# A change to a kernel

A Trainium2 kernel in Tile. Each change is traced through the code before it is run; then its result is given, and at the end why.

## The inputs

From the reference program:

~~~python
D_MODEL = 2048
BATCH = 1
SEQ = 1024
DEPTH = 1
GMLP_CHUNK = 128
GMLP_GROUPS = 4
GMLP_GROUP_DIM = 128
GMLP_WIDTH = GMLP_GROUPS * GMLP_GROUP_DIM
DN_HEADS = 8
DN_HEAD_DIM = 128
DN_WIDTH = DN_HEADS * DN_HEAD_DIM
DN_CONV = 4
DN_CHUNK = 64
XA_HEADS = 4
XA_HEAD_DIM = 128
XA_WIDTH = XA_HEADS * XA_HEAD_DIM
N_MEM = 256
MIX_WIDTH = GMLP_WIDTH + DN_WIDTH + XA_WIDTH
EPS = 1e-6
SEG_WIDTHS = (GMLP_WIDTH, GMLP_WIDTH, GMLP_WIDTH,
              DN_WIDTH, DN_WIDTH, DN_WIDTH, DN_WIDTH, DN_HEADS, DN_HEADS,
              XA_WIDTH, XA_WIDTH)
IN_WIDTH = sum(SEG_WIDTHS)
SPLIT_POINTS = tuple(sum(SEG_WIDTHS[:i + 1]) for i in range(len(SEG_WIDTHS) - 1))
kernel_name = "hybrid_gmlp_gated_deltanet_memxattn_block"
_drawn_inputs = setup_inputs
def setup_inputs(seed: int = 0) -> dict:
    key = jax.random.key(seed)
    ks = jax.random.split(key, 16)
    f32 = jnp.float32
    nrm = lambda k_, shp: jax.random.normal(k_, shp, f32)
    x = nrm(ks[0], (BATCH, SEQ, D_MODEL))
    mem = nrm(ks[1], (BATCH, N_MEM, D_MODEL))
    ln_g = 1.0 + 0.1 * nrm(ks[2], (DEPTH, D_MODEL))
    w_in = nrm(ks[3], (DEPTH, D_MODEL, IN_WIDTH)) * D_MODEL ** -0.5
    gmlp_ln_g = 1.0 + 0.1 * nrm(ks[4], (DEPTH, GMLP_WIDTH))
    gmlp_ln_b = 0.1 * nrm(ks[5], (DEPTH, GMLP_WIDTH))
    gmlp_ws = nrm(ks[6], (DEPTH, GMLP_GROUPS, GMLP_CHUNK, GMLP_CHUNK)) * GMLP_CHUNK ** -0.5
    gmlp_bs = 1.0 + 0.1 * nrm(ks[7], (DEPTH, GMLP_GROUPS, GMLP_CHUNK))
    conv_w = nrm(ks[8], (DEPTH, DN_CONV, 3 * DN_WIDTH)) * DN_CONV ** -0.5
    dn_a_log = jnp.log(jax.random.uniform(ks[9], (DEPTH, DN_HEADS), f32, minval=1.0, maxval=16.0))
    dt = jnp.exp(jax.random.uniform(ks[10], (DEPTH, DN_HEADS), f32,
                                    minval=math.log(1e-3), maxval=math.log(1e-1)))
    dn_dt_bias = dt + jnp.log(-jnp.expm1(-dt))
    dn_norm_g = 1.0 + 0.1 * nrm(ks[11], (DEPTH, DN_HEAD_DIM))
    mem_norm_g = 1.0 + 0.1 * nrm(ks[12], (DEPTH, D_MODEL))
    w_mem_kv = nrm(ks[13], (DEPTH, D_MODEL, 2 * XA_WIDTH)) * D_MODEL ** -0.5
    w_out = nrm(ks[14], (DEPTH, MIX_WIDTH, D_MODEL)) * MIX_WIDTH ** -0.5
    final_g = 1.0 + 0.1 * nrm(ks[15], (D_MODEL,))
    return {"x": x, "mem": mem, "ln_g": ln_g, "w_in": w_in,
            "gmlp_ln_g": gmlp_ln_g, "gmlp_ln_b": gmlp_ln_b, "gmlp_ws": gmlp_ws, "gmlp_bs": gmlp_bs,
            "conv_w": conv_w, "dn_a_log": dn_a_log, "dn_dt_bias": dn_dt_bias, "dn_norm_g": dn_norm_g,
            "mem_norm_g": mem_norm_g, "w_mem_kv": w_mem_kv, "w_out": w_out, "final_g": final_g}
def setup_inputs(seed=0):
    import zlib
    import numpy as np
    out = dict(_drawn_inputs(seed))
    spreads = {}
    factors = {'gmlp_ln_g': 4.471,
     'gmlp_ln_b': 4.129,
     'gmlp_bs': 3.209,
     'mem_norm_g': 8.0,
     'dn_norm_g': 3.029}
    for name, (base, spread) in spreads.items():
        noise = np.random.default_rng([zlib.crc32(name.encode()), seed]).standard_normal(out[name].shape)
        drawn = base * np.exp(spread * noise) if base else spread * noise
        out[name] = __import__('jax').numpy.asarray(drawn.astype(out[name].dtype))
    for name, factor in factors.items():
        out[name] = (out[name] * factor).astype(out[name].dtype)
    return out
~~~

## The kernel

This version passes the check below.

~~~python
import math
from contextlib import ExitStack
import concourse.bass as bass
import concourse.tile as tile
from concourse import mybir
from concourse.masks import make_identity
from concourse._compat import with_exitstack
F32 = mybir.dt.float32
F32R = mybir.dt.float32r
AF = mybir.ActivationFunctionType
ALU = mybir.AluOpType
AX = mybir.AxisListType
PSUM = bass.MemoryType.PSUM
DRAM = bass.MemoryType.DRAM
P = 128
D = 2048
KT = D // P
NQ = 4
SEQ = 1024
HT = 512
NT = HT // P
NMEM = 256
GW, DW, XW = 512, 1024, 512
NG, NH, NX = 4, 8, 4
EPS = 1e-6
C_U, C_V, C_Z = 0, GW, 2 * GW
C_Q = 3 * GW
C_K = C_Q + DW
C_DV = C_K + DW
C_DZ = C_DV + DW
C_AB = C_DZ + DW
C_CQ = C_AB + 2 * NH
C_CZ = C_CQ + XW
KP = 4
NEG = -1.0e30
GELU_C = math.sqrt(2.0 / math.pi)
@with_exitstack
def kernel_body(
    ctx: ExitStack,
    tc: tile.TileContext,
    x: bass.AP,
    mem: bass.AP,
    ln_g: bass.AP,
    w_in: bass.AP,
    gmlp_ln_g: bass.AP,
    gmlp_ln_b: bass.AP,
    gmlp_ws: bass.AP,
    gmlp_bs: bass.AP,
    conv_w: bass.AP,
    dn_a_log: bass.AP,
    dn_dt_bias: bass.AP,
    dn_norm_g: bass.AP,
    mem_norm_g: bass.AP,
    w_mem_kv: bass.AP,
    w_out: bass.AP,
    final_g: bass.AP,
    out: bass.AP,
):
    nc = tc.nc
    x, mem, w_in, out = x[0], mem[0], w_in[0], out[0]
    w_mem_kv, w_out, conv_w = w_mem_kv[0], w_out[0], conv_w[0]
    cst = ctx.enter_context(tc.tile_pool(name="cst", bufs=1))
    act = ctx.enter_context(tc.tile_pool(name="act", bufs=1))
    wp = ctx.enter_context(tc.tile_pool(name="wp", bufs=1))
    dr = ctx.enter_context(tc.tile_pool(name="dr", bufs=1, space=DRAM))
    uid = [0]
    def T(pool, shape, tag, bufs, dt=F32):
        uid[0] += 1
        return pool.tile(list(shape), dt, name=f"{tag}_{uid[0]}", tag=tag, bufs=bufs)
    def C(shape, name):
        return cst.tile(list(shape), F32, name=name, tag=name)
    def bc(ap, n):
        return ap.unsqueeze(ap.ndim).to_broadcast(list(ap.shape) + [n])
    def rep(ap, n):
        return ap.unsqueeze(1).to_broadcast([ap.shape[0], n, ap.shape[1]])
    V, S, G, PE = nc.vector, nc.scalar, nc.gpsimd, nc.tensor
    pp = ctx.enter_context(tc.tile_pool(name="pp", bufs=1))
    ps = ctx.enter_context(tc.tile_pool(name="ps", bufs=1, space=PSUM))
    def acc():
        return T(ps, [P, HT], "acc", 2)
    def tpb():
        return T(ps, [P, HT], "tp", 2)
    def dnb():
        return T(ps, [P, HT], "dn", 4)
    def load_rows(src, tag):
        xh = [T(pp, [P, 2, HT], tag, 2) for _ in range(2)]
        for c2 in range(2):
            nc.sync.dma_start(
                xh[c2], src[:, c2 * 2 * HT : (c2 + 1) * 2 * HT].rearrange("p (c n) -> p c n", n=HT)
            )
        return xh
    mem_rows = [load_rows(mem[0:P], "inv")]
    rows = C([P, P], "rows")
    nc.sync.dma_start(rows[0:96], conv_w.rearrange("k (c p) -> (k c) p", p=P))
    nc.sync.dma_start(rows[96:112], ln_g[0].rearrange("(c p) -> c p", p=P))
    nc.sync.dma_start(rows[112:128], mem_norm_g[0].rearrange("(c p) -> c p", p=P))
    mem_rows.append(load_rows(mem[P : 2 * P], "gt2"))
    ident = C([P, P], "ident")
    make_identity(nc, ident)
    ones = C([P, P], "ones")
    G.memset(ones, 1.0)
    utri = C([P, P], "utri")
    G.affine_select(out=utri, in_=ones, compare_op=ALU.is_ge, fill=0.0, base=0,
                    pattern=[[1, P]], channel_multiplier=-1)
    mneg = C([P, P], "mneg")
    G.memset(mneg, 0.0)
    G.affine_select(out=mneg, in_=mneg, compare_op=ALU.is_ge, fill=NEG, base=0,
                    pattern=[[1, P]], channel_multiplier=-1)
    mhalf = C([P, 32], "mhalf")
    G.memset(mhalf, -0.5)
    def rsqrt_to(o, a):
        G.tensor_tensor(out=o, in0=a, in1=mhalf[:, : a.shape[1]], op=ALU.pow)
    rows2 = C([9, P], "rows2")
    nc.sync.dma_start(rows2[0:4], gmlp_ln_g[0].rearrange("(c p) -> c p", p=P))
    nc.sync.dma_start(rows2[4:8], gmlp_ln_b[0].rearrange("(c p) -> c p", p=P))
    nc.sync.dma_start(rows2[8:9], dn_norm_g)
    dtb = C([P, NH], "dtb")
    nc.sync.dma_start(dtb, dn_dt_bias[0].partition_broadcast(P))
    nal = C([P, NH], "nal")
    nc.sync.dma_start(nal, dn_a_log[0].partition_broadcast(P))
    S.activation(nal, nal, AF.Exp)
    V.tensor_scalar(nal, nal, -1.0, None, op0=ALU.mult)
    pt = tpb()
    PE.transpose(pt[:, 0:P], rows, ident)
    PE.transpose(pt[:, P : P + 9], rows2, ident[0:9, 0:9])
    cw = C([P, 96], "cw")
    V.tensor_scalar(cw, pt[:, 0:96], 0.5, None, op0=ALU.mult)
    gcol = C([P, 32], "gcol")
    V.tensor_copy(gcol, pt[:, 96:128])
    col2 = C([P, 9], "col2")
    V.tensor_scalar(col2[:, 0:8], pt[:, P : P + 8], 0.25, None, op0=ALU.mult)
    V.tensor_scalar(col2[:, 8:9], pt[:, P + 8 : P + 9], 0.5, None, op0=ALU.mult)
    abf = T(pp, [P, KT, 16], "E", 2)
    nc.sync.dma_start(abf, w_in[:, C_AB : C_AB + 16].rearrange("(k p) c -> p k c", p=P))
    abw = cst.tile([P, KT * 32 + 96], F32R, name="abw", tag="abw")
    V.tensor_scalar(abw[:, KT * 32 :], ident[:, 0:96], 0.0, None, op0=ALU.mult)
    abv = abw[:, 0 : KT * 32].rearrange("p (k c) -> p k c", c=32)
    S.copy(abv[:, :, 0:16], abf)
    V.tensor_tensor(out=abv[:, :, 16:32], in0=abf, in1=abv[:, :, 0:16], op=ALU.subtract)
    halo = C([P, 24, 3], "halo")
    V.memset(halo, 0.0)
    st = [C([P, P], f"st{h}") for h in range(NH)]
    for h in range(NH):
        V.memset(st[h], 0.0)
    mix_d = [dr.tile([KT, P, HT], F32, name=f"mixd{h}", tag=f"mixd{h}") for h in range(2)]
    hT_d = dr.tile([KT, P, HT], F32, name="hTd", tag="hTd")
    later = []
    def split_to(hi, lo, src, eng=None):
        S.copy(hi, src)
        (eng or G).tensor_tensor(out=lo, in0=src, in1=hi, op=ALU.subtract)
    def w_piece(src, eng=None, rawtag=None):
        raw = T(pp, src.shape, *rawtag) if rawtag else T(wp, src.shape, "wraw", 3)
        nc.sync.dma_start(raw, src)
        hi = T(wp, src.shape, "whi", 4, F32R)
        lo = T(wp, src.shape, "wlo", 4, F32R)
        split_to(hi, lo, raw, eng)
        return hi, lo
    def proj(w, c0, rhs, engs=(None,)):
        n = rhs(0)[0].shape[-1]
        a = acc()
        todo = later[:]
        later.clear()
        for kp in range(KT // KP):
            hi, lo = w_piece(
                w[kp * KP * P : (kp + 1) * KP * P, c0 : c0 + P].rearrange("(k p) c -> p k c", p=P),
                engs[kp % len(engs)],
            )
            for kk in range(KP):
                k = kp * KP + kk
                rh, rl = rhs(k)
                PE.matmul(a[:, :n], hi[:, kk], rh, start=k == 0, stop=False)
                PE.matmul(a[:, :n], hi[:, kk], rl, start=False, stop=False)
                PE.matmul(a[:, :n], lo[:, kk], rh, start=False, stop=k == KT - 1)
        for fn in todo:
            fn()
        return a
    def flush():
        while later:
            later.pop(0)()
    def norm_rows(xh):
        xt = [xh[c // 2][:, c % 2] for c in range(4)]
        ss = T(pp, [P, 4], "ss", 4)
        for c in range(4):
            jk = T(pp, [P, HT], "jk", 1)
            S.activation(jk, xt[c], AF.Square, accum_out=ss[:, c : c + 1])
        r = T(pp, [P, 2], "rr", 4)
        V.tensor_reduce(r[:, 0:1], ss, axis=AX.X, op=ALU.add)
        V.tensor_scalar(r[:, 0:1], r[:, 0:1], 1.0 / D, EPS, op0=ALU.mult, op1=ALU.add)
        rsqrt_to(r[:, 1:2], r[:, 0:1])
        for c in range(4):
            V.tensor_scalar(xt[c], xt[c], r[:, 1:2], None, op0=ALU.mult)
        return xt
    def spread(xt, g0, put):
        for q in range(NQ):
            tp = tpb()
            for k in range(4):
                PE.transpose(tp[:, k * P : (k + 1) * P], xt[q][:, k * P : (k + 1) * P], ident)
            hg = T(pp, [P, 4, P], "tn", 3)
            V.tensor_tensor(
                out=hg, in0=tp.rearrange("p (k t) -> p k t", t=P),
                in1=bc(gcol[:, g0 + 4 * q : g0 + 4 * q + 4], P), op=ALU.mult,
            )
            put(q, hg)
    def act_quads(n=HT):
        his = [T(act, [P, 4, HT], "ahi", 4, F32R) for _ in range(NQ)]
        los = [T(act, [P, 4, HT], "alo", 4, F32R) for _ in range(NQ)]
        return his, los
    mhi, mlo = [], []
    for i in range(KT // 2):
        mhi.append(T(pp, [P, 2, NMEM], ("kT", "qT")[i % 2], 4, F32R))
        mlo.append(T(pp, [P, 2, NMEM], ("vs", "kd")[i % 2], 4, F32R))
    def mrhs(k):
        return mhi[k // 2][:, k % 2], mlo[k // 2][:, k % 2]
    for mt in range(2):
        xt = norm_rows(mem_rows[mt])
        def put_mem(q, hg, mt=mt):
            for k in range(2):
                sl = slice(mt * P, (mt + 1) * P)
                split_to(mhi[2 * q + k][:, :, sl], mlo[2 * q + k][:, :, sl], hg[:, 2 * k : 2 * k + 2], (V, G)[k])
        spread(xt, 16, put_mem)
    his0, los0 = act_quads()
    def prep0(tt):
        xt = norm_rows(load_rows(x[tt * P : (tt + 1) * P], ("ut2", "inv", "gt2", "ut2")[tt]))
        def put(q, hg):
            sl = slice(tt * P, (tt + 1) * P)
            split_to(his0[q][:, :, sl], los0[q][:, :, sl], hg, (V, G)[q % 2])
        spread(xt, 0, put)
    mkT, mv = [], []
    for h in range(NX):
        a = proj(w_mem_kv, h * P, mrhs, (None, V))
        t = C([P, NMEM], f"mkT{h}")
        S.copy(t, a[:, :NMEM])
        mkT.append(t)
        if h % 2 == 0:
            prep0(h // 2)
    for h in range(NX):
        a = proj(w_mem_kv, XW + h * P, mrhs, (None, V))
        vt = T(pp, [P, NMEM], "E", 2)
        S.copy(vt, a[:, :NMEM])
        t = C([P, 2, P], f"mv{h}")
        mv.append(t)
        def turn(vt=vt, t=t):
            tp = dnb()
            for mt in range(2):
                PE.transpose(tp[:, mt * P : (mt + 1) * P], vt[:, mt * P : (mt + 1) * P], ident)
            S.copy(t, tp[:, :NMEM].rearrange("p (m e) -> p m e", e=P))
        later.append(turn)
        if h % 2 == 0:
            prep0(2 + h // 2)
    wsT = [C([P, P], f"wsT{g}") for g in range(NG)]
    bt = [C([P, P], f"bt{g}") for g in range(NG)]
    def gmlp_consts():
        bsb = T(pp, [P, NG * P], "E", 2)
        nc.sync.dma_start(bsb, gmlp_bs[0].rearrange("g t -> (g t)").partition_broadcast(P))
        V.tensor_scalar(bsb, bsb, 0.25, None, op0=ALU.mult)
        wt = T(pp, [P, NG, P], "E", 2)
        nc.sync.dma_start(wt, gmlp_ws[0].rearrange("g t s -> t g s"))
        tp = dnb()
        for g in range(NG):
            PE.transpose(tp[:, g * P : (g + 1) * P], wt[:, g], ident)
        for g in range(NG):
            V.tensor_tensor(out=wsT[g], in0=tp[:, g * P : (g + 1) * P], in1=utri, op=ALU.mult)
        tp = dnb()
        for g in range(NG):
            sl = slice(g * P, (g + 1) * P)
            PE.matmul(tp[:, sl], ones, wsT[g], start=True, stop=True)
            V.scalar_tensor_tensor(bt[g], tp[:, sl], col2[:, 4 + g : 5 + g], bsb[:, sl], op0=ALU.mult, op1=ALU.add)
    later.append(gmlp_consts)
    def prep1(tt):
        xt = norm_rows(load_rows(x[HT + tt * P : HT + (tt + 1) * P], ("inv", "gt2")[tt % 2]))
        def put(q, hg):
            nc.sync.dma_start(
                hT_d[4 * q : 4 * q + 4, :, tt * P : (tt + 1) * P].rearrange("k p n -> p k n"), hg
            )
        spread(xt, 0, put)
    RTAGS = (
        (("kT", 4, 1), ("qT", 4, 1)) * 2
        + (("E", 2, 1), ("E", 2, 1), ("gt2", 2, 2), ("E", 2, 1), ("E", 2, 1), ("inv", 2, 2), ("inv", 2, 2), ("gt2", 2, 2)),
        (("gt2", 2, 2), ("inv", 2, 2), ("ut2", 2, 2), ("gt2", 2, 2), ("inv", 2, 2), ("ut2", 2, 2)) * 2,
    )
    def reload(src, tags):
        his, los = act_quads()
        k, i = 0, 0
        while k < KT:
            tag, bufs, n = tags[i]
            raw = T(pp, [P, n, HT], tag, bufs)
            nc.sync.dma_start(raw, src[k : k + n].rearrange("k p n -> p k n"))
            for kk in range(n):
                split_to(his[k // 4][:, k % 4], los[k // 4][:, k % 4], raw[:, kk], (V, G)[k % 2])
                k += 1
            i += 1
        return his, los
    def half(hf, his, los):
        def rhs(k):
            return his[k // 4][:, k % 4], los[k // 4][:, k % 4]
        def project(c0):
            return proj(w_in, c0, rhs)
        def store_mix(k, t):
            nc.sync.dma_start(mix_d[hf][k], t)
        def tanh_gate(a, o):
            t = T(pp, [P, HT], "tn", 3)
            S.activation(t, a, AF.Tanh, scale=0.5)
            V.scalar_tensor_tensor(o, t, 1.0, a, op0=ALU.add, op1=ALU.mult)
        def to_tokens(src):
            tp = tpb()
            for tt in range(NT):
                PE.transpose(tp[:, tt * P : (tt + 1) * P], src[:, tt * P : (tt + 1) * P], ident)
            return tp.rearrange("p (t c) -> p t c", c=P)
        def gelu2(a, o):
            S.copy(o, a)
            t = T(pp, [P, HT], "tn", 3)
            S.activation(t, o, AF.Square)
            V.tensor_scalar(t, t, 0.044715 * GELU_C, GELU_C, op0=ALU.mult, op1=ALU.add)
            V.tensor_tensor(out=t, in0=t, in1=o, op=ALU.mult)
            S.activation(t, t, AF.Tanh)
            V.scalar_tensor_tensor(o, t, 1.0, o, op0=ALU.add, op1=ALU.mult)
        vk = [T(pp, [P, GW], tag, 4) for tag in ("ai", "ai", "kd", "kd")]
        for g in range(NG):
            a = project(C_V + g * P)
            gv = T(pp, [P, HT], "vs", 4)
            gelu2(a, gv)
            def turn(g=g, gv=gv):
                tp = to_tokens(gv)
                for tt in range(NT):
                    S.copy(vk[tt][:, g * P : (g + 1) * P], tp[:, tt])
            later.append(turn)
            if hf == 0:
                later.append(lambda g=g: prep1(g))
        def layer_norm():
            for tt in range(NT):
                bst = T(pp, [P, 6], "bst", 2)
                V.bn_stats(bst, vk[tt])
                mvr = T(pp, [P, 3], "mvr", 2)
                V.bn_aggr(mvr[:, 0:2], bst)
                V.tensor_scalar(mvr[:, 1:2], mvr[:, 1:2], 4.0 * EPS, None, op0=ALU.add)
                rsqrt_to(mvr[:, 2:3], mvr[:, 1:2])
                V.tensor_scalar(vk[tt], vk[tt], mvr[:, 0:1], mvr[:, 2:3], op0=ALU.subtract, op1=ALU.mult)
        later.append(layer_norm)
        for g in range(NG):
            u = T(pp, [P, HT], "qT", 4)
            gelu2(project(C_U + g * P), u)
            z = T(pp, [P, HT], "kT", 4)
            tanh_gate(project(C_Z + g * P), z)
            V.tensor_tensor(out=z, in0=z, in1=u, op=ALU.mult)
            def gate(g=g, u=u, z=z):
                d = tpb()
                for tt in range(NT):
                    PE.matmul(d[:, tt * P : (tt + 1) * P], vk[tt][:, g * P : (g + 1) * P], wsT[g],
                              start=True, stop=True)
                V.scalar_tensor_tensor(u.rearrange("p (t c) -> p t c", c=P), d.rearrange("p (t c) -> p t c", c=P),
                                       col2[:, g : g + 1], rep(bt[g], NT), op0=ALU.mult, op1=ALU.add)
                V.tensor_tensor(out=u, in0=u, in1=z, op=ALU.mult)
                store_mix(g, u)
            later.append(gate)
        sm = 1.0 / math.sqrt(P)
        for h in range(NX):
            cq = T(pp, [P, HT], "kT", 4)
            S.copy(cq, project(C_CQ + h * P))
            pT = [T(pp, [P, HT], "vs", 4) for _ in range(2)]
            def scores(h=h, cq=cq, pT=pT):
                for t2 in range(2):
                    d = tpb()
                    for j in range(2):
                        tt = 2 * t2 + j
                        PE.matmul(d[:, j * NMEM : (j + 1) * NMEM], cq[:, tt * P : (tt + 1) * P], mkT[h],
                                  start=True, stop=True)
                    dv = d.rearrange("p (j m) -> p j m", m=NMEM)
                    mx = T(pp, [P, 4], "mx", 4)
                    V.tensor_reduce(mx[:, 0:2], dv, axis=AX.X, op=ALU.max)
                    V.tensor_scalar(mx[:, 0:2], mx[:, 0:2], -sm, None, op0=ALU.mult)
                    pr = T(pp, [P, 2, NMEM], "E", 2)
                    for j in range(2):
                        S.activation(pr[:, j], dv[:, j], AF.Exp, bias=mx[:, j : j + 1], scale=sm,
                                     accum_out=mx[:, 2 + j : 3 + j])
                    V.reciprocal(mx[:, 2:4], mx[:, 2:4])
                    V.tensor_tensor(out=pr, in0=pr, in1=bc(mx[:, 2:4], NMEM), op=ALU.mult)
                    tp = tpb()
                    for m in range(2):
                        for j in range(2):
                            PE.transpose(tp[:, (2 * m + j) * P : (2 * m + j + 1) * P],
                                         pr[:, j, m * P : (m + 1) * P], ident)
                    for m in range(2):
                        S.copy(pT[m][:, t2 * 2 * P : (t2 + 1) * 2 * P], tp[:, 2 * m * P : (2 * m + 2) * P])
            later.append(scores)
            z = T(pp, [P, HT], "qT", 4)
            tanh_gate(project(C_CZ + h * P), z)
            def mixin(h=h, pT=pT, z=z):
                d = tpb()
                for m in range(2):
                    PE.matmul(d, mv[h][:, m], pT[m], start=m == 0, stop=m == 1)
                V.scalar_tensor_tensor(z, d, 0.5, z, op0=ALU.mult, op1=ALU.mult)
                store_mix(NG + NH + h, z)
            later.append(mixin)
        NU = NT * NH
        a = acc()
        for k in range(KT):
            rh, rl = rhs(k)
            wk = abw[:, k * 32 : k * 32 + P]
            PE.matmul(a, wk, rh, start=k == 0, stop=False)
            PE.matmul(a, wk, rl, start=False, stop=k == KT - 1)
        ab = T(pp, [32, HT], "tn", 3)
        S.copy(ab, a[0:32])
        sc = T(pp, [P, 12, NT, NH], "sc", 1)
        beta, gg, gc, egl, edk, ngb = (sc[:, i] for i in range(6))
        w0, w1, w2, w3, w4, egc = (sc[:, i] for i in range(6, 12))
        gc_d = dr.tile([NT, NH, P], F32, name=f"gcd{hf}", tag=f"gcd{hf}")
        def decays():
            tp = tpb()
            for tt in range(NT):
                PE.transpose(tp[:, tt * 32 : tt * 32 + 32], ab[:, tt * P : (tt + 1) * P], ident[0:32, 0:32])
            abt = T(pp, [P, NT, 2 * NH], "abt", 1)
            tpv = tp[:, 0 : NT * 32].rearrange("p (t c) -> p t c", c=32)
            S.copy(abt, tpv[:, :, 0 : 2 * NH])
            V.tensor_tensor(out=abt, in0=abt, in1=tpv[:, :, 2 * NH :], op=ALU.add)
            S.activation(beta, abt[:, :, NH:], AF.Tanh, scale=0.5)
            V.tensor_scalar(beta, beta, 1.0, 0.5, op0=ALU.add, op1=ALU.mult)
            V.tensor_tensor(out=w0, in0=abt[:, :, 0:NH], in1=rep(dtb, NT), op=ALU.add)
            S.activation(w1, w0, AF.Abs)
            S.activation(w1, w1, AF.Exp, scale=-1.0)
            V.tensor_scalar(w2, w1, 2.0, None, op0=ALU.add)
            V.reciprocal(w2, w2)
            V.tensor_tensor(out=w2, in0=w1, in1=w2, op=ALU.mult)
            V.tensor_tensor(out=w3, in0=w2, in1=w2, op=ALU.mult)
            V.tensor_scalar(w4, w3, 1.0 / 15.0, None, op0=ALU.mult)
            for c in (13.0, 11.0, 9.0, 7.0, 5.0, 3.0):
                V.scalar_tensor_tensor(w4, w4, 1.0 / c, w3, op0=ALU.add, op1=ALU.mult)
            V.scalar_tensor_tensor(w4, w4, 1.0, w2, op0=ALU.add, op1=ALU.mult)
            V.tensor_scalar(w0, w0, 0.0, None, op0=ALU.max)
            V.scalar_tensor_tensor(w0, w4, 2.0, w0, op0=ALU.mult, op1=ALU.add)
            V.tensor_tensor(out=gg, in0=w0, in1=rep(nal, NT), op=ALU.mult)
            dp = dnb()
            ggf = gg.rearrange("p t h -> p (t h)")
            PE.matmul(dp[:, 0:NU], utri, ggf, start=True, stop=True)
            PE.matmul(dp[:, NU : 2 * NU], ones, ggf, start=True, stop=True)
            gcf = gc.rearrange("p t h -> p (t h)")
            V.tensor_copy(gcf, dp[:, 0:NU])
            S.activation(egl.rearrange("p t h -> p (t h)"), dp[:, NU : 2 * NU], AF.Exp)
            V.tensor_tensor(out=edk.rearrange("p t h -> p (t h)"), in0=dp[:, NU : 2 * NU], in1=gcf, op=ALU.subtract)
            S.activation(edk, edk, AF.Exp)
            S.activation(egc, gc, AF.Exp)
            V.tensor_scalar(ngb, egc, -1.0, None, op0=ALU.mult)
            tp = tpb()
            PE.transpose(tp[0:NU, 0:P], gcf, ident)
            gr = T(pp, [NU, P], "gr", 1)
            V.tensor_copy(gr, tp[0:NU, 0:P])
            nc.sync.dma_start(gc_d.rearrange("t h p -> (t h) p"), gr)
        later.append(decays)
        def conv(which, h, o):
            ct = which * NH + h
            a = project((C_Q, C_K, C_DV)[which] + h * P)
            xr = T(pp, [P, HT + 3], "xr", 2)
            V.tensor_copy(xr[:, 0:3], halo[:, ct])
            S.copy(xr[:, 3:], a)
            V.tensor_copy(halo[:, ct], xr[:, HT : HT + 3])
            w = [cw[:, k * 24 + ct : k * 24 + ct + 1] for k in range(4)]
            V.tensor_scalar(o, xr[:, 0:HT], w[0], None, op0=ALU.mult)
            for k in range(1, 4):
                V.scalar_tensor_tensor(o, xr[:, k : k + HT], w[k], o, op0=ALU.mult, op1=ALU.add)
            t = T(pp, [P, HT], "tn", 3)
            S.activation(t, o, AF.Tanh)
            V.scalar_tensor_tensor(o, t, 1.0, o, op0=ALU.add, op1=ALU.mult)
        def sumsq(o, src):
            for tt in range(NT):
                jk = T(pp, [P, P], "jq", 1)
                S.activation(jk, src[:, tt], AF.Square, accum_out=o[:, tt : tt + 1])
        def qk(h, q, k, hs, gt):
            qt = to_tokens(q)
            sumsq(hs[:, 0], qt)
            kt = to_tokens(k)
            sumsq(hs[:, 1], kt)
            kd = T(pp, [P, NT, P], "kd", 4)
            V.tensor_tensor(out=kd, in0=kt, in1=bc(edk[:, :, h], P), op=ALU.mult)
            V.tensor_scalar(hs[:, 0:2], hs[:, 0:2], EPS, None, op0=ALU.add)
            V.reciprocal(hs[:, 3], hs[:, 1])
            V.tensor_tensor(out=hs[:, 3], in0=hs[:, 3], in1=beta[:, :, h], op=ALU.mult)
            V.tensor_scalar(hs[:, 2], hs[:, 3], -1.0, None, op0=ALU.mult)
            rsqrt_to(hs[:, 4], hs[:, 1])
            V.tensor_tensor(out=hs[:, 4], in0=hs[:, 4], in1=hs[:, 1], op=ALU.mult)
            e = T(pp, [P, NT, P], "E", 2)
            nc.sync.dma_start(e, gc_d[:, h].partition_broadcast(P))
            eg = T(pp, [P, NT, P], "tn", 3)
            S.activation(eg, e, AF.Exp)
            for tt in range(NT):
                V.scalar_tensor_tensor(e[:, tt], e[:, tt], gc[:, tt, h : h + 1], mneg,
                                       op0=ALU.subtract, op1=ALU.min)
            S.activation(e, e, AF.Exp)
            ch = T(pp, [P, NT, 2, P], "inv", 2, F32R)
            cl = T(pp, [P, NT, 2, P], "inv", 2, F32R)
            for i, src in enumerate((k, q)):
                split_to(ch[:, :, i], cl[:, :, i], src.rearrange("p (t c) -> p t c", c=P))
            ai = T(pp, [P, NT, P], "ai", 4)
            for t2 in range(NT // 2):
                d = dnb()
                for j in range(2):
                    tt = 2 * t2 + j
                    dd = d[:, j * 2 * P : (j + 1) * 2 * P]
                    PE.matmul(dd, ch[:, tt, 0], ch[:, tt], start=True, stop=False)
                    PE.matmul(dd, ch[:, tt, 0], cl[:, tt], start=False, stop=False)
                    PE.matmul(dd, cl[:, tt, 0], ch[:, tt], start=False, stop=True)
                dv = d.rearrange("p (t s c) -> p t s c", s=2, c=P)
                for j in range(2):
                    tt = 2 * t2 + j
                    V.scalar_tensor_tensor(gt[:, tt], dv[:, j, 0], hs[:, 2, tt : tt + 1], e[:, tt],
                                           op0=ALU.mult, op1=ALU.mult)
                ts = slice(2 * t2, 2 * t2 + 2)
                V.tensor_tensor(out=ai[:, ts], in0=dv[:, :, 1], in1=e[:, ts], op=ALU.mult)
            V.tensor_tensor(out=q, in0=q, in1=eg.rearrange("p t c -> p (t c)"), op=ALU.mult)
            return kd, ai
        def inverse(gt):
            gd = T(pp, [32, 32, 32], "inv", 2)
            gv = gt.rearrange("p h t i -> p (h t) i")
            gdr = T(dr, [32, 32, 32], "gdr", 2)
            for b in range(4):
                sl = slice(b * 32, (b + 1) * 32)
                nc.sync.dma_start(gdr[b * 8 : (b + 1) * 8].rearrange("c j i -> j c i"), gv[sl, :, sl])
            nc.sync.dma_start(gd, gdr)
            ti = T(pp, [32, 32, 32], "inv", 2)
            tmp = T(pp, [32, 256], "tn", 3)
            G.memset(ti, 0.0)
            G.affine_select(out=ti, in_=ti, compare_op=ALU.not_equal, fill=1.0, base=0,
                            pattern=[[1, 32], [-1, 32]], channel_multiplier=0)
            for j in range(31):
                n, m = 31 - j, j + 1
                tv = tmp[:, 0 : n * m].rearrange("p (n m) -> p n m", m=m)
                V.tensor_tensor(out=tv, in0=bc(gd[:, j, j + 1 :], m), in1=rep(ti[:, j, 0:m], n), op=ALU.mult)
                V.tensor_tensor(out=ti[:, j + 1 :, 0:m], in0=ti[:, j + 1 :, 0:m], in1=tv, op=ALU.add)
            V.tensor_copy(gd.rearrange("p i m -> p m i"), ti)
            tdr = T(dr, [32, 32, 32], "tdr", 2)
            nc.sync.dma_start(tdr, ti)
            udr = T(dr, [32, 32, 32], "udr", 2)
            nc.sync.dma_start(udr, gd)
            return tdr, udr
        def levels(gt, tdr, udr):
            NB = 2 * NT
            g = gt.rearrange("p h t i -> p (h t) i")
            t = T(pp, [P, NB, 64], "tT", 1)
            ut = T(pp, [P, 2, NT, P], "ut2", 2)
            u = ut.rearrange("p h t i -> p (h t) i")
            G.memset(t[0:64], 0.0)
            G.memset(u, 0.0)
            for b in range(4):
                sl = slice(b * 32, (b + 1) * 32)
                if b < 3:
                    c0 = 32 * (b % 2)
                    nc.sync.dma_start(t[sl, :, c0 : c0 + 32], tdr[b * 8 : (b + 1) * 8].rearrange("c i j -> i c j"))
                nc.sync.dma_start(u[sl, :, sl], udr[b * 8 : (b + 1) * 8].rearrange("c i j -> i c j"))
            y = T(pp, [P, NB, 32], "yT", 1)
            d = dnb()
            d32 = d[:, 0 : NB * 32].rearrange("p (c m) -> p c m", m=32)
            for c in range(NB):
                for b in (0, 64):
                    PE.matmul(d32[b + 32 : b + 64, c], g[b : b + 32, c, b + 32 : b + 64], t[b : b + 32, c, 0:32],
                              start=True, stop=True)
            for b in (0, 64):
                S.copy(y[b + 32 : b + 64], d32[b + 32 : b + 64])
            du = dnb()
            d32 = du[:, 0 : NB * 32].rearrange("p (c m) -> p c m", m=32)
            for c in range(NB):
                for b in (0, 64):
                    PE.matmul(d32[b : b + 32, c], y[b + 32 : b + 64, c], u[b + 32 : b + 64, c, b + 32 : b + 64],
                              start=True, stop=True)
                PE.matmul(d32[32:64, c], u[32:64, c, 32:64], y[32:64, c], start=True, stop=True)
            for b in (0, 64):
                V.tensor_copy(u[b : b + 32, :, b + 32 : b + 64], d32[b : b + 32])
            S.copy(t[32:64, :, 0:32], d32[32:64])
            y2 = T(pp, [P, NB, 64], "y2", 1)
            d = dnb()
            d64 = d.rearrange("p (c m) -> p c m", m=64)
            for c in range(NB):
                PE.matmul(d64[64:P, c], g[0:64, c, 64:P], t[0:64, c], start=True, stop=True)
            S.copy(y2[64:P], d64[64:P])
            d = dnb()
            d64 = d.rearrange("p (c m) -> p c m", m=64)
            for c in range(NB):
                PE.matmul(d64[0:64, c], y2[64:P, c], u[64:P, c, 64:P], start=True, stop=True)
            V.tensor_copy(u[0:64, :, 64:P], d64[0:64])
            return ut
        def v_rows(v, hs):
            vs = T(pp, [P, NT, P], "vs", 4)
            V.tensor_tensor(out=vs, in0=to_tokens(v), in1=bc(hs[:, 4], P), op=ALU.mult)
            return vs
        def scan(h, q, k, kd, hs, ai, u, vs):
            s = st[h]
            for tt in range(NT):
                sl = slice(tt * P, (tt + 1) * P)
                d = dnb()
                PE.matmul(d[:, 0:P], k[:, sl], s, start=True, stop=True)
                r3 = T(pp, [P, P], "r3", 2)
                V.scalar_tensor_tensor(r3, d[:, 0:P], ngb[:, tt, h : h + 1], vs[:, tt],
                                       op0=ALU.mult, op1=ALU.add)
                d = dnb()
                PE.matmul(d[:, 0:P], u[:, tt], r3, start=True, stop=True)
                w = T(pp, [P, P], "ww", 2)
                S.activation(w, d[:, 0:P], AF.Copy, scale=hs[:, 3, tt : tt + 1])
                d = dnb()
                PE.matmul(d[:, 0:P], q[:, sl], s, start=True, stop=False)
                PE.matmul(d[:, 0:P], ai[:, tt], w, start=False, stop=True)
                S.copy(vs[:, tt], d[:, 0:P])
                d2 = dnb()
                PE.matmul(d2[:, 0:P], kd[:, tt], w, start=True, stop=True)
                V.scalar_tensor_tensor(s, s, egl[:, tt, h : h + 1], d2[:, 0:P], op0=ALU.mult, op1=ALU.add)
        def heads_out(h, hs, ob, z):
            sumsq(hs[:, 5], ob)
            V.reciprocal(hs[:, 6], hs[:, 0])
            V.tensor_scalar(hs[:, 6], hs[:, 6], 1.0 / P, None, op0=ALU.mult)
            V.tensor_tensor(out=hs[:, 7], in0=hs[:, 6], in1=hs[:, 5], op=ALU.mult)
            V.tensor_scalar(hs[:, 7], hs[:, 7], 1.0 / P, EPS, op0=ALU.mult, op1=ALU.add)
            V.tensor_scalar(hs[:, 8], hs[:, 0], float(P), None, op0=ALU.mult)
            V.tensor_tensor(out=hs[:, 8], in0=hs[:, 7], in1=hs[:, 8], op=ALU.mult)
            rsqrt_to(hs[:, 9], hs[:, 8])
            V.tensor_tensor(out=ob, in0=ob, in1=bc(hs[:, 9], P), op=ALU.mult)
            tp = dnb()
            for tt in range(NT):
                PE.transpose(tp[:, tt * P : (tt + 1) * P], ob[:, tt], ident)
            V.scalar_tensor_tensor(z, tp, col2[:, 8:9], z, op0=ALU.mult, op1=ALU.mult)
            store_mix(NG + h, z)
        for p in range(NH // 2):
            hp = (2 * p, 2 * p + 1)
            gt = T(pp, [P, 2, NT, P], "gt2", 2)
            qs, ks, hss, rest = [], [], [], []
            vss = [None, None]
            for i, h in enumerate(hp):
                q = T(pp, [P, HT], "qT", 4)
                conv(0, h, q)
                k = T(pp, [P, HT], "kT", 4)
                conv(1, h, k)
                hs = T(pp, [P, 10, NT], "hs", 4)
                qs.append(q)
                ks.append(k)
                hss.append(hs)
                later.append(lambda h=h, q=q, k=k, hs=hs, i=i: rest.append(qk(h, q, k, hs, gt[:, i])))
            for i, h in enumerate(hp):
                v = T(pp, [P, HT], "tn", 3)
                conv(2, h, v)
                def v_later(i=i, v=v):
                    vss[i] = v_rows(v, hss[i])
                later.append(v_later)
            inv = inverse(gt)
            def gate(i):
                z = T(pp, [P, HT], "zg", 4)
                tanh_gate(project(C_DZ + hp[i] * P), z)
                return z
            zs = [gate(0)]
            ut = levels(gt, *inv)
            for i, h in enumerate(hp):
                kd, ai = rest[i]
                scan(h, qs[i], ks[i], kd, hss[i], ai, ut[:, i], vss[i])
            zs.append(gate(1))
            for i, h in enumerate(hp):
                fn = lambda h=h, hs=hss[i], ob=vss[i], z=zs[i]: heads_out(h, hs, ob, z)
                later.append(lambda fn=fn: later.append(fn))
        flush()
    half(0, his0, los0)
    half(1, *reload(hT_d, RTAGS[0]))
    fg = [T(pp, [P, HT], "ai", 4) for _ in range(4)]
    for c in range(4):
        nc.sync.dma_start(fg[c], final_g[c * HT : (c + 1) * HT].partition_broadcast(P))
    for hf in range(2):
        his, los = reload(mix_d[hf], RTAGS[hf])
        ys = [[None] * 4 for _ in range(NT)]
        ssy = [T(pp, [P, 4], "ssy", 8) for _ in range(NT)]
        def finish(tt, hf=hf, ys=ys, ssy=ssy):
            r = T(pp, [P, 2], "ry", 4)
            V.tensor_reduce(r[:, 0:1], ssy[tt], axis=AX.X, op=ALU.add)
            V.tensor_scalar(r[:, 0:1], r[:, 0:1], 1.0 / D, EPS, op0=ALU.mult, op1=ALU.add)
            rsqrt_to(r[:, 1:2], r[:, 0:1])
            r0 = hf * HT + tt * P
            for c in range(4):
                y = ys[tt][c]
                if c % 2:
                    S.activation(y, y, AF.Copy, scale=r[:, 1:2])
                else:
                    V.tensor_scalar(y, y, r[:, 1:2], None, op0=ALU.mult)
                nc.sync.dma_start(out[r0 : r0 + P, c * HT : (c + 1) * HT], y)
        for c in range(4):
            cs = slice(c * HT, (c + 1) * HT)
            first, last = hf == 0 and c == 0, hf == 1 and c == 3
            for tts in ((0, 1), (2, 3)) if first or last else ((0, 1, 2, 3),):
                if first or last:
                    aa = [acc() for _ in tts]
                elif (hf * 4 + c) % 2:
                    aa = [tpb(), tpb(), acc(), acc()]
                else:
                    aa = [dnb() for _ in tts]
                def product(i, tt, k, hi, lo):
                    sl = slice(tt * P, (tt + 1) * P)
                    mh, ml = his[k // 4][:, k % 4, sl], los[k // 4][:, k % 4, sl]
                    PE.matmul(aa[i], mh, hi, start=k == 0, stop=False)
                    PE.matmul(aa[i], mh, lo, start=False, stop=False)
                    PE.matmul(aa[i], ml, hi, start=False, stop=k == KT - 1)
                held = []
                for k in range(KT):
                    w = w_piece(w_out[k * P : (k + 1) * P, cs], (G, V)[k % 2], ("tn", 3) if k % 2 else None)
                    if later and k % 3 == 2:
                        later.pop(0)()
                    if last and k >= KT - 4:
                        held.append((k, *w))
                    else:
                        for i, tt in enumerate(tts):
                            product(i, tt, k, *w)
                for i, tt in enumerate(tts):
                    for w in held:
                        product(i, tt, *w)
                for i, tt in enumerate(tts):
                    y = T(pp, [P, HT], (("kT", "qT"), ("vs", "kd"))[c % 2][tt // 2], 4)
                    xr = T(pp, [P, HT], "E", 2)
                    r0 = hf * HT + tt * P
                    nc.sync.dma_start(xr, x[r0 : r0 + P, cs])
                    V.tensor_tensor(out=y, in0=aa[i], in1=xr, op=ALU.add)
                    jk = T(pp, [P, HT], "jk", 1)
                    S.activation(jk, y, AF.Square, accum_out=ssy[tt][:, c : c + 1])
                    (V if last else G).tensor_tensor(out=y, in0=y, in1=fg[c], op=ALU.mult)
                    ys[tt][c] = y
                    if last:
                        finish(tt)
                    elif c == 3:
                        later.append(lambda tt=tt, finish=finish: finish(tt))
_INS = ['x', 'mem', 'ln_g', 'w_in', 'gmlp_ln_g', 'gmlp_ln_b', 'gmlp_ws', 'gmlp_bs', 'conv_w', 'dn_a_log',
        'dn_dt_bias', 'dn_norm_g', 'mem_norm_g', 'w_mem_kv', 'w_out', 'final_g']
_OUTS = [((1, 1024, 2048), 'float32')]
def kernel(**inputs):
    import numpy as _np
    import concourse.bacc as _bacc
    import concourse.tile as _tile
    from concourse import mybir as _mybir
    from concourse.bass_utils import run_bass_kernel_spmd as _run
    nc = _bacc.Bacc("TRN2", target_bir_lowering=False, num_devices=1)
    arrays, args = {}, []
    for name in _INS:
        a = _np.ascontiguousarray(inputs[name])
        arrays[f"in_{name}_dram"] = a
        args.append(nc.dram_tensor(f"in_{name}_dram", a.shape, _mybir.dt.from_np(a.dtype), kind="ExternalInput").ap())
    for i, (shape, dtype) in enumerate(_OUTS):
        dt = _mybir.dt.from_np(_np.dtype(dtype))
        args.append(nc.dram_tensor(f"out_{i}_dram", shape, dt, kind="ExternalOutput").ap())
    with _tile.TileContext(nc) as tc:
        kernel_body(tc, *args)
    r = _run(nc, [arrays], core_ids=[0])
    got = tuple(r.results[0][f"out_{i}_dram"] for i in range(len(_OUTS)))
    return got[0]
~~~

## The check

Each version is built for the chip and then run in the instruction-level simulator with its race detector on. The run must end, and the outputs must be finite and agree with the reference within bounds. A version can fail by a data race, a semaphore race, a deadlock, NaN or inf, wrong values, a read of memory that it has not written, or a refusal by the build. The simulator fills memory that was never written with NaN and refuses most reads of bytes that still belong to an earlier tile. Tile gives a tile its slot at its first write; tiles of one tag take their slots in the order in which the code first writes them, while other ready work may be reordered; a deadlock over slots is found when the kernel is built. The race detector takes semaphore waits and drains, with what follows from them, as order. Queue order serves between TensorE's matmuls and transposes, except in the row-tile case below; on another engine it does not order a compute instruction's write after an earlier compute instruction's read, whatever the distance. It also counts as data races, when nothing orders them, two engines on one PSUM bank and 32-partition quadrant, reads included; two matmuls from different row tiles of one tiling mode into one bank and quadrant; and two Pool instructions in which different Q7 cores both read or both write the same 16 partitions, the cores being counted from each operand's start partition. A wait on an engine's compute instruction covers its earlier compute instructions. Most reads of SBUF or PSUM bytes last written under another tensor's name are refused, padding included.

## Change 1, to the kernel above

~~~diff
--- before.py
+++ after.py
@@ -228,8 +228,8 @@
     mkT, mv = [], []
     for h in range(NX):
         a = proj(w_mem_kv, h * P, mrhs, (None, V))
-        t = C([P, NMEM], f"mkT{h}")
-        S.copy(t, a[:, :NMEM])
+        t = cst.tile([P, 2, NMEM], F32R, name=f"mkT{h}", tag=f"mkT{h}")
+        split_to(t[:, 0], t[:, 1], a[:, :NMEM], V)
         mkT.append(t)
         if h % 2 == 0:
             prep0(h // 2)
@@ -237,13 +237,13 @@
         a = proj(w_mem_kv, XW + h * P, mrhs, (None, V))
         vt = T(pp, [P, NMEM], "E", 2)
         S.copy(vt, a[:, :NMEM])
-        t = C([P, 2, P], f"mv{h}")
+        t = cst.tile([P, 2, 2, P], F32R, name=f"mv{h}", tag=f"mv{h}")
         mv.append(t)
         def turn(vt=vt, t=t):
             tp = dnb()
             for mt in range(2):
                 PE.transpose(tp[:, mt * P : (mt + 1) * P], vt[:, mt * P : (mt + 1) * P], ident)
-            S.copy(t, tp[:, :NMEM].rearrange("p (m e) -> p m e", e=P))
+            split_to(t[:, 0], t[:, 1], tp[:, :NMEM].rearrange("p (m e) -> p m e", e=P), V)
         later.append(turn)
         if h % 2 == 0:
             prep0(2 + h // 2)
@@ -354,16 +354,19 @@
             later.append(gate)
         sm = 1.0 / math.sqrt(P)
         for h in range(NX):
-            cq = T(pp, [P, HT], "kT", 4)
-            S.copy(cq, project(C_CQ + h * P))
-            pT = [T(pp, [P, HT], "vs", 4) for _ in range(2)]
+            cq = [T(pp, [P, HT], "kT", 4, F32R) for _ in range(2)]
+            split_to(*cq, project(C_CQ + h * P), V)
+            pT = [[T(pp, [P, HT], tag, 4, F32R) for tag in ("vs", "kd")] for _ in range(2)]
             def scores(h=h, cq=cq, pT=pT):
                 for t2 in range(2):
                     d = tpb()
                     for j in range(2):
                         tt = 2 * t2 + j
-                        PE.matmul(d[:, j * NMEM : (j + 1) * NMEM], cq[:, tt * P : (tt + 1) * P], mkT[h],
-                                  start=True, stop=True)
+                        sl = slice(tt * P, (tt + 1) * P)
+                        dj = d[:, j * NMEM : (j + 1) * NMEM]
+                        PE.matmul(dj, cq[0][:, sl], mkT[h][:, 0], start=True, stop=False)
+                        PE.matmul(dj, cq[0][:, sl], mkT[h][:, 1], start=False, stop=False)
+                        PE.matmul(dj, cq[1][:, sl], mkT[h][:, 0], start=False, stop=True)
                     dv = d.rearrange("p (j m) -> p j m", m=NMEM)
                     mx = T(pp, [P, 4], "mx", 4)
                     V.tensor_reduce(mx[:, 0:2], dv, axis=AX.X, op=ALU.max)
@@ -380,14 +383,17 @@
                             PE.transpose(tp[:, (2 * m + j) * P : (2 * m + j + 1) * P],
                                          pr[:, j, m * P : (m + 1) * P], ident)
                     for m in range(2):
-                        S.copy(pT[m][:, t2 * 2 * P : (t2 + 1) * 2 * P], tp[:, 2 * m * P : (2 * m + 2) * P])
+                        sl = slice(t2 * 2 * P, (t2 + 1) * 2 * P)
+                        split_to(pT[m][0][:, sl], pT[m][1][:, sl], tp[:, 2 * m * P : (2 * m + 2) * P], V)
             later.append(scores)
             z = T(pp, [P, HT], "qT", 4)
             tanh_gate(project(C_CZ + h * P), z)
             def mixin(h=h, pT=pT, z=z):
                 d = tpb()
                 for m in range(2):
-                    PE.matmul(d, mv[h][:, m], pT[m], start=m == 0, stop=m == 1)
+                    PE.matmul(d, mv[h][:, 0, m], pT[m][0], start=m == 0, stop=False)
+                    PE.matmul(d, mv[h][:, 0, m], pT[m][1], start=False, stop=False)
+                    PE.matmul(d, mv[h][:, 1, m], pT[m][0], start=False, stop=m == 1)
                 V.scalar_tensor_tensor(z, d, 0.5, z, op0=ALU.mult, op1=ALU.mult)
                 store_mix(NG + NH + h, z)
             later.append(mixin)
~~~

### Trace

1. The hunks, in order.
- Hunk 1: each `mkT{h}` goes from `C([P, NMEM])` to an F32R `cst` tile `[P, 2, NMEM]`. It is filled by `split_to` on S and V from an `acc` bank.
- Hunk 2: each `mv{h}` goes from `[P, 2, P]` to F32R `[P, 2, 2, P]`, filled by `split_to` from a `dn` bank.
- Hunk 3: `cq` becomes two `kT` tiles. `pT` becomes two pairs with tags `vs` and `kd`. The score product becomes three matmuls.
- Hunk 4: `pT` is filled through `split_to` from a `tp` bank.
- Hunk 5: the mixin product becomes six matmuls over `mv` and `pT` hi and lo.

2. Operands of the splits. `split_to` issues `S.copy(hi, src)` and then `(eng or G).tensor_tensor(out=lo, in0=src, in1=hi, op=ALU.subtract)`. With a PSUM source, Pool would be illegal, since GpSimd has no PSUM port. All four changed calls pass `V`: `split_to(t[:, 0], t[:, 1], a[:, :NMEM], V)`, the `turn` call, the `cq` call and the `pT` call. The Trainium skill's PSUM page allows a VectorE instruction one tensor input from PSUM. Here `in0` is PSUM and `in1` is the SBUF hi part, so the form is legal. All the outputs lie in SBUF.

3. Can S and V meet on one PSUM bank? Within one split, V reads `hi`, which S wrote, so V follows S. In hunk 4, `S.copy` for m=1 reads columns 256..511 of `tp` while V may still read columns 0..255 for m=0. The two reads share a bank and all quadrants, and the PSUM page says reads against reads collide. Both accesses are to one tensor `tp`, though, and Tile orders same-bank pairs of two engines within a tensor. The m=1 copy therefore waits for the m=0 subtraction. It costs time but is not a race.

4. Shapes. `t[:, 0]` of `mkT` is `[128, 256]`, equal to `a[:, :NMEM]`. `t[:, 0]` of `mv` is `[128, 2, 128]`, equal to the rearranged `tp[:, :NMEM]`. `mv[h][:, 0, m]` picks hi block m and `mv[h][:, 1, m]` picks lo block m, both `[128, 128]`. `split_to(*cq, project(...), V)` unpacks to hi, lo, src, eng. Each shape agrees with its use.

5. Accumulation flags.
- Scores, j=0: start on hi·hi, then two additions into columns 0..255. For j=1 the start clears the bank's bits but not its data, and j=0 is already complete, so its sums stay.
- Mixin: m=0 starts once and adds twice; m=1 adds three times, with stop on the last.
- The terms are hi·hi, hi·lo and lo·hi, the right expansion. No value error shows here.

6. Slots of `kT` (4). GMLP z tiles for g=0..3 hold all four. `gate(3)` is emitted inside `project(C_CQ)` for h=0, before the split writes. `cq` of h=0 takes the slots of z0 and z1, h=1 those of z2 and z3, and h=2 those of h=0, whose `scores(0)` was emitted in `project(C_CZ)` of h=0. For h=3 the slots come from h=1 in the same way. No cycle appears.

7. Slots of `vs` and `kd` (4 each). `scores(h)` is emitted in `project(C_CZ + h * P)` and `mixin(h)` in the next projection, before `scores(h+1)`. Two tiles of each tag live per head. In `kd`, `vk[2]` and `vk[3]` hold two slots until `gate(3)`, which comes before `scores(0)`. Head 0 takes the other two, head 1 those of `vk`. For h=3, `mixin(3)` runs in the first `conv` projection, ahead of any `qk`, which takes `kd` next. These also turn without deadlock.

8. Unwritten reads. Both halves of each `pT` tile are written, t2=0 giving columns 0..255 and t2=1 columns 256..511, before `mixin`. Both halves of `mkT` and `mv` are written before `half`. Every byte has its writer under its own name.

9. Space: the `cst` growth is permanent. `mkT` grows by 4 × 1024 bytes and `mv` by 4 × 1024, so 8192 bytes per partition. The `kT`, `vs` and `kd` tiles keep 2048 bytes, so those tags do not grow. Is there room? The sum in bytes per partition follows, small tiles rounded up to 32.
- `cst` before: six 512-byte slots 3072, `mhalf` 128, `dtb` and `nal` 64, `cw` 384, `gcol` 128, `col2` 64, `abw` 2432, `halo` 288, `st` 4096, `mkT` 4096, `mv` 4096, `wsT` 2048, `bt` 2048. Total 22944.
- `act`: 8 × 8192 = 65536.
- `wp`: (3 + 4 + 4) × 2048 = 22528.

10. The `pp` pool, by tag.
- `inv`, `gt2`, `ut2`: 2 × 4096 each, 24576.
- `kT`, `qT`, `vs`, `kd`, `ai`, `zg`: 4 × 2048 each, 49152.
- `E` 4096, `tn` 6144, `jk` 2048, `xr` 2 × 2080 = 4160: 16448.
- `tT` 2048, `yT` 1024, `y2` 2048, `r3` 1024, `ww` 1024: 7168.
- `sc` 1536, `abt` 256, `gr` 512, `jq` 512, `hs` 640: 3456.
- `ss` 128, `rr` 128, `bst` 64, `mvr` 64, `mx` 128, `ssy` 256, `ry` 128: 896.
- Total 101696.

11. Sum before: 22944 + 65536 + 22528 + 101696 = 212704. The Trainium skill's SBUF page gives 224 KiB active less 16 KiB of DMA-descriptor scratch, about 208 KiB, which is 212992. The passing kernel fits with 288 bytes left. After the change the sum is 220896, which is 7904 bytes over. All four pools are entered through `ctx.enter_context` at the top and stay open for the whole body, so their tags never share bytes. Rounding cannot account for nearly 8 KiB: leaving out every small tile's padding recovers a few hundred bytes at most.

12. Weighing. The arithmetic, operand rules, bank order and slot order of the new code all close. The permanent growth of `mkT` and `mv` does not: it needs 8192 bytes where 288 remain. Allocation happens at the build, ahead of any simulated instruction, so this would be met first on every schedule. The forecast is a refusal by the build for lack of SBUF space; the remaining doubt is whether the usable limit is exactly 208 KiB.

Verdict before the run: the build refuses it (chance of passing: 6 in 100).

### Result

The version was refused by the build.

~~~text
ValueError: Not enough space for pool "pp" with 99.3125 kb per partition, max_allocated=0 in MemoryType.SB. There was 91.4375 kb per partition left
  Pool allocated at kernel.py:77
  line 743, in kernel: kernel_body(tc, *args)
~~~

## Trying a fix

Steps 9 to 12 found it. Step 10's 101696 bytes are the message's 99.3125 kb for pool "pp"; 91.4375 kb left is 8064 bytes short. The permanent F32R `mkT` and `mv` add 8192. Repair: keep F32 masters in `cst`, split each head into idle `zg` slots.

~~~diff
--- before.py
+++ after.py
@@ -229,6 +229,6 @@
     for h in range(NX):
         a = proj(w_mem_kv, h * P, mrhs, (None, V))
-        t = cst.tile([P, 2, NMEM], F32R, name=f"mkT{h}", tag=f"mkT{h}")
-        split_to(t[:, 0], t[:, 1], a[:, :NMEM], V)
+        t = C([P, NMEM], f"mkT{h}")
+        S.copy(t, a[:, :NMEM])
         mkT.append(t)
         if h % 2 == 0:
@@ -238,5 +238,5 @@
         vt = T(pp, [P, NMEM], "E", 2)
         S.copy(vt, a[:, :NMEM])
-        t = cst.tile([P, 2, 2, P], F32R, name=f"mv{h}", tag=f"mv{h}")
+        t = C([P, 2, P], f"mv{h}")
         mv.append(t)
         def turn(vt=vt, t=t):
@@ -244,5 +244,5 @@
             for mt in range(2):
                 PE.transpose(tp[:, mt * P : (mt + 1) * P], vt[:, mt * P : (mt + 1) * P], ident)
-            split_to(t[:, 0], t[:, 1], tp[:, :NMEM].rearrange("p (m e) -> p m e", e=P), V)
+            S.copy(t, tp[:, :NMEM].rearrange("p (m e) -> p m e", e=P))
         later.append(turn)
         if h % 2 == 0:
@@ -359,4 +359,6 @@
             pT = [[T(pp, [P, HT], tag, 4, F32R) for tag in ("vs", "kd")] for _ in range(2)]
             def scores(h=h, cq=cq, pT=pT):
+                kw = T(pp, [P, 2, NMEM], "zg", 4, F32R)
+                split_to(kw[:, 0], kw[:, 1], mkT[h], V)
                 for t2 in range(2):
                     d = tpb()
@@ -365,7 +367,7 @@
                         sl = slice(tt * P, (tt + 1) * P)
                         dj = d[:, j * NMEM : (j + 1) * NMEM]
-                        PE.matmul(dj, cq[0][:, sl], mkT[h][:, 0], start=True, stop=False)
-                        PE.matmul(dj, cq[0][:, sl], mkT[h][:, 1], start=False, stop=False)
-                        PE.matmul(dj, cq[1][:, sl], mkT[h][:, 0], start=False, stop=True)
+                        PE.matmul(dj, cq[0][:, sl], kw[:, 0], start=True, stop=False)
+                        PE.matmul(dj, cq[0][:, sl], kw[:, 1], start=False, stop=False)
+                        PE.matmul(dj, cq[1][:, sl], kw[:, 0], start=False, stop=True)
                     dv = d.rearrange("p (j m) -> p j m", m=NMEM)
                     mx = T(pp, [P, 4], "mx", 4)
@@ -390,9 +392,11 @@
             tanh_gate(project(C_CZ + h * P), z)
             def mixin(h=h, pT=pT, z=z):
+                mw = T(pp, [P, 2, 2, P], "zg", 4, F32R)
+                split_to(mw[:, 0], mw[:, 1], mv[h], V)
                 d = tpb()
                 for m in range(2):
-                    PE.matmul(d, mv[h][:, 0, m], pT[m][0], start=m == 0, stop=False)
-                    PE.matmul(d, mv[h][:, 0, m], pT[m][1], start=False, stop=False)
-                    PE.matmul(d, mv[h][:, 1, m], pT[m][0], start=False, stop=m == 1)
+                    PE.matmul(d, mw[:, 0, m], pT[m][0], start=m == 0, stop=False)
+                    PE.matmul(d, mw[:, 0, m], pT[m][1], start=False, stop=False)
+                    PE.matmul(d, mw[:, 1, m], pT[m][0], start=False, stop=m == 1)
                 V.scalar_tensor_tensor(z, d, 0.5, z, op0=ALU.mult, op1=ALU.mult)
                 store_mix(NG + NH + h, z)
~~~

`cst` returns to 22944 bytes. `kw` and `mw` are 2048 bytes each and fit the existing four `zg` slots, so the total is that of the passing kernel. Each is read only inside its own `scores` or `mixin`, and `mixin(3)` is emitted before the first `gate(0)` writes `zg`, so no slot cycle appears. What remains is the risk of a fault in the split products that the refusal hid; steps 5 to 8 speak against one. Chance of passing: 90 in 100.

The patched version passed the check.

The pass confirms that the pools fit and that the score and mixin products, each in three split terms, run within bounds, with `kw` and `mw` sharing `zg`; it was not run on a chip. The patch cures the fault and adds no order beyond data and slots. It gives up the ready-made hi and lo parts of `mkT` and `mv`: both halves split them anew. No hunk was tested alone.

## Why change 1 failed

A pool must fit in what the pools placed before it leave; that rule is in the message. Each of the eight tiles has its own tag in `cst`, which stays open for the whole body, so each added byte is permanent. Before the change 93632 + 8192 = 101824 bytes were left, so the kernel above had only 128 bytes to spare. The SBUF page of the Trainium skill gives about 208 KiB usable.

On a chip. The build refuses this version, so no program exists and nothing reaches a chip.

The trace in hindsight. The forecast was right, by the right cause. Steps 9 to 11 decided it.

Step 11 is false in "288 bytes left" and "7904 bytes over": the message gives 128 and 8064. Step 12 repeats the first in "where 288 remain". The 160 bytes between lie outside `pp`, in space or a limit that the printed lines do not show. Step 1 is false in "Hunk 5": the diff has four hunks, and the mixin product stands in the fourth. Step 8 is false in "Both halves of `mkT` and `mv` are written before `half`": the `turn` of h=3 is still in `later` when `half(0)` begins, so `mv[3]` is written in the first projection of `half`, which is still ahead of any `mixin`.

The doubt about the exact limit is settled only as far as the shortage; the message prints no limit. The patched version bears out the forms of the score and mixin products, the `cq` and `pT` splits and their slots. The splits of `mkT` and `mv` straight from PSUM, which steps 2 to 4 found sound, are not in the patched version: it splits SBUF copies instead.

To carry over. When a change widens tiles, take the growth of each tag's slot times its `bufs`, sum it over the tags, and compare it with the bytes that all the pools open at the same time leave.
